# A change to a kernel

A Trainium2 kernel in Tile. Each change is traced through the code before it is run; then its result is given, and at the end why.

## The inputs

From the reference program:

~~~python
D_MODEL = 1024
BATCH = 1
SEQ = 256
DEPTH = 2
CHUNK = 64
QBLOCK = 128
MIX_WIDTH = D_MODEL
HEAD_DIM = 64
CONV_WIDTH = MIX_WIDTH // 4
CONV_K = 3
ATT_WIDTH = (MIX_WIDTH - CONV_WIDTH) // 2
DSA_HEADS = ATT_WIDTH // HEAD_DIM
CHK_HEADS = ATT_WIDTH // HEAD_DIM
ROPE_DIM = HEAD_DIM // 4
ROPE_THETA = 500000.0
IDX_HEADS = 8
IDX_DIM = 32
IDX_ROPE_DIM = IDX_DIM // 4
TOPK_MAX = 256
BAND_CHUNKS = 8
REL_CLIP = 128
REL_SIZE = (CHUNK - 1) + REL_CLIP + 1
MEM_LEN = 256
MEM_HEADS = 4
MEM_HEAD_DIM = D_MODEL // MEM_HEADS
D_FF = 4 * D_MODEL
LN_EPS = 1e-5
ALPHA = (2.0 * DEPTH) ** 0.25
BETA = (8.0 * DEPTH) ** -0.25
IN_SIZES = (CONV_WIDTH, CONV_WIDTH, CONV_WIDTH,
            DSA_HEADS * HEAD_DIM, HEAD_DIM, HEAD_DIM,
            IDX_HEADS * IDX_DIM, IDX_DIM, IDX_HEADS,
            CHK_HEADS * HEAD_DIM, CHK_HEADS * HEAD_DIM, CHK_HEADS * HEAD_DIM)
IN_WIDTH = sum(IN_SIZES)
DEPTH_2 = 4
N_MIXERS = 3
PLE_DIM = 256
EPS = 1e-6
N_NORMS = 5
RET_HEADS = 4
def setup_inputs(seed=0):
    out = dict(first_inputs(seed))
    for name, value in second_inputs(seed + 1).items():
        if name != "x":
            out[name + "_2"] = value
    return out
def setup_inputs(seed=0):
    import zlib
    import numpy as np
    out = dict(_drawn_inputs(seed))
    spreads = {}
    factors = {'gm_ln_b_2': 8.0}
    for name, (base, spread) in spreads.items():
        noise = np.random.default_rng([zlib.crc32(name.encode()), seed]).standard_normal(out[name].shape)
        drawn = base * np.exp(spread * noise) if base else spread * noise
        out[name] = __import__('jax').numpy.asarray(drawn.astype(out[name].dtype))
    for name, factor in factors.items():
        out[name] = (out[name] * factor).astype(out[name].dtype)
    return out
~~~

## The kernel

This version passes the check below. Parts that the changes do not touch are left out, as marked.

~~~python
import math
from contextlib import ExitStack
import concourse.bass as bass
import concourse.tile as tile
from concourse import mybir
from concourse._compat import with_exitstack
F32 = mybir.dt.float32
F32R = mybir.dt.float32r
I32 = mybir.dt.int32
AF = mybir.ActivationFunctionType
ALU = mybir.AluOpType
AX = mybir.AxisListType
P = 128
D = 1024
ALPHA = 4.0 ** 0.25
IALPHA = 1.0 / ALPHA
LN_EPS = 1e-5
EPS = 1e-6
NEG = -1e30
LAG = 2
STEPS = 1
LAGS = {"A": 1, "B": 1, "cq": 1, "ck": 1, "cv": 1, "F": 1, "H": 1, "mo": 4, "ff1": 4, "ff2": 3,
        "rq": 4, "rk": 4, "rv": 1, "rg": 1, "dq": 1, "dk": 1, "dv": 1, "gv": 3, "gu": 1,
        "fg": 5, "fu": 5, "fo": 4, "pg": 5}
SPLIT_AHEAD = 1
LOAD_AHEAD = 6
WBUFS = 14
DEFER = (1, 1, 1, 1, 1, 1, 1, 1)
MKV = {(0, 0): "M", (0, 1): "M", (0, 2): "M", (0, 3): (0, 0), (1, 0): (0, 2), (1, 1): "M", (1, 2): "M", (1, 3): (1, 0)}
PU = "tr"
RBUFS = 5
BANKS = {"pj": ("pj", 2), "tr": ("tr", 2), "acc": ("pa{t}", 2), "at": ("pa{t}", 2)}
EB = ("E", 2)
ETB = ("ET", 2)
XBUFS = 4
BACK, CUT = 1, 3
HI_ENG = "s"
LO_ENG = "v"
CB_W = 2 * 2 * 128 + 4 + 4 + 4 * 128
# ... lines 40 to 47 left out
):
    nc = tc.nc
    V, S, G, T = nc.vector, nc.scalar, nc.gpsimd, nc.tensor
    const = ctx.enter_context(tc.tile_pool(name="const", bufs=1))
    wr = ctx.enter_context(tc.tile_pool(name="wr", bufs=RBUFS))
    wp = ctx.enter_context(tc.tile_pool(name="wp", bufs=WBUFS))
    sb = ctx.enter_context(tc.tile_pool(name="sb", bufs=1))
    sm = ctx.enter_context(tc.tile_pool(name="sm", bufs=2))
    ps = ctx.enter_context(tc.tile_pool(name="ps", bufs=2, space=bass.MemoryType.PSUM))
    dr = ctx.enter_context(tc.tile_pool(name="dr", bufs=XBUFS, space=bass.MemoryType.DRAM))
    tiles = {}
    shared = {}
    def order_of(n):
        seq = [("in", 0)]
        for j in range(1, n):
            seq.append(("in", j))
            if j < n - 2:
                seq.append(("out", j - 1))
        return seq + [("out", j) for j in range(max(n - 3, 0), n)]
    plan = []
    def colblock(key, mat, c0, n, gain=None):
        v = mat.rearrange("(k p) n -> p k n", p=P)
        for i in range(4):
            plan.append((key + (i,), "w", [P, 2, n], v[:, 2 * i:2 * i + 2, c0:c0 + n],
                         gain and (gain[0], gain[1], 2 * i)))
    def rowblock(key, mat, kts):
        v = mat.rearrange("(k p) n -> p k n", p=P)
        for i, k in enumerate(kts):
            plan.append((key + (i,), "w", [P, 1, D], v[:, k:k + 1, :], None))
    def aux(key, tag, shape, src):
        plan.append((key, tag, shape, src, None))
    def bcast_row(ap2d):
        n = ap2d.shape[-1]
        return ap2d.broadcast(0, P) if hasattr(ap2d, "broadcast") else ap2d.partition_broadcast(P)
    def memory_blocks(l, pos):
        return [j for j in range(4) if MKV[l, j] == pos]
    def fill(l, which):
        for m in range(2):
            for j in memory_blocks(m, (l, which)):
                colblock(("mkv", m, j), w_mkv[m], 512 * j, 512)
    MIXG = [("A", 1152, 424), ("B", 768, 384), ("cq", 1576, 384), ("ck", 1960, 384),
            ("cv", 2344, 384), ("F", 0, 512), ("H", 512, 256)]
    MIXK = [0, 1, 5, 6, 7, 2, 3, 4]
# ... lines 91 to 119 left out
    FG = [(512 * j, min(512, 2816 - 512 * j)) for j in range(6)]
    for i in range(4):
        if i % 3 == 0:
# ... lines 123 to 127 left out
            for what, h in order_of(4):
                if what == "in":
                    colblock(("rv", i, h), ret_in[r], 2048 + 512 * h, 512, (i, 0))
                    colblock(("rg", i, h), ret_in[r], 4096 + 512 * h, 512, (i, 0))
                else:
# ... lines 133 to 172 left out
    BUFS = {"big8": 2, "grow": 1, "kv": 4}
    def load(limit):
        while state["load"] < len(plan) and wnum[plan[state["load"]][0]] <= limit:
# ... lines 176 to 178 left out
            if tag == "w":
                t_ = wr.tile([P, 1024], F32, tag="wraw", name=nm)
# ... lines 181 to 183 left out
            else:
                t_ = sb.tile(shape, F32, tag=tag, name=nm, bufs=BUFS[tag])
                nc.sync.dma_start(t_, src)
                tiles[key] = t_
    def split(limit):
        while state["split"] < len(weights) and state["split"] <= limit:
# ... lines 190 to 197 left out
            for i in range(2):
                h_ = wp.tile([P, 512], F32R, tag="wh", name="wh")[:, :step]
                l_ = wp.tile([P, 512], F32R, tag="wl", name="wl")[:, :step]
                r_ = raw[:, i * step:(i + 1) * step]
                tiles[key].append((h_, l_))
                if gain:
                    gc = ngc[:, gain[0], gain[1], gain[2] + i:gain[2] + i + 1]
                    if he == "s":
                        S.activation(h_, r_, AF.Copy, scale=gc)
                    else:
                        V.tensor_scalar(out=h_, in0=r_, scalar1=gc, scalar2=None, op0=ALU.mult)
                    V.scalar_tensor_tensor(out=l_, in0=r_, scalar=gc, in1=h_.bitcast(F32), op0=ALU.mult,
                                           op1=ALU.subtract)
                else:
                    copy(he, h_, r_)
                    (V if le == "v" else G).tensor_tensor(out=l_, in0=r_, in1=h_.bitcast(F32), op=ALU.subtract)
    def load_rows(src, t, tag):
        r = []
        for h in range(2):
            a = sb.tile([P, 512], F32, tag=f"{tag}{t}", name="row", bufs=2)
            nc.sync.dma_start(a, src[t * P:(t + 1) * P, 512 * h:512 * h + 512])
            r.append(a)
        return r
    tab = const.tile([P, P + 8], F32, name="tab")
# ... lines 222 to 227 left out
    pos_i = const.tile([P, 2], I32, name="pos_i")
    nc.sync.dma_start(pos_i, positions.rearrange("o (t p) -> p (o t)", p=P))
    lnc = const.tile([P, 2, 3, 2, 8], F32, name="lnc")
    ngc = const.tile([P, 4, 3, 8], F32, name="ngc")
    gbs = const.tile([P, 8], F32, name="gbs")
    cwc = const.tile([P, 2, 2, 3], F32, name="cwc")
    def load_columns():
        nc.sync.dma_start(lnc, ln_cols)
        with nc.allow_non_contiguous_dma(reason="a few words a partition"):
            for l in range(2):
                for c in range(2):
                    nc.sync.dma_start(cwc[:, l, c, :], conv_w[l, :, c * P:(c + 1) * P].rearrange("j p -> p j"))
        nc.sync.dma_start(ngc, ng_cols)
        nc.sync.dma_start(gbs, gm_bs)
    identr = const.tile([P, P], F32R, name="identr")
    V.tensor_copy(identr, ident)
    mhalf = const.tile([P, 1], F32, name="mhalf")
    G.memset(mhalf, -0.5)
    def bank(kind, t, shape, nm):
        tag, n = BANKS[kind]
        return ps.tile(shape, F32, tag=tag.format(t=t), name=nm, bufs=n)
    def transpose4(t, srcs, nm, kind="tr"):
        p = bank(kind, t, [P, 4, P], nm)
        for i, s in enumerate(srcs):
            T.transpose(p[:, i, :], s, ident)
        return p
    def copy(eng, o, i):
        if eng == "s":
            S.copy(o, i)
        else:
            V.tensor_copy(o, i)
    def rsqrt(dst, var_eps):
        G.tensor_tensor(out=dst, in0=var_eps, in1=mhalf, op=ALU.pow)
    def small(shape, nm):
        return sm.tile(shape, F32, tag=nm, name=nm,
                       bufs=1 if nm[:-1] in ("rope", "bn", "gst", "dex") else 2)
    class Parts:
        def __init__(self):
            self.banks = []
        def hi(self, k):
            return self.banks[k // 4][0][:, k % 4, :]
        def lo(self, k):
            return self.banks[k // 4][1][:, k % 4, :]
    def newbank(t):
        return tuple(sb.tile([P, 4, P], F32R, tag=f"h{t}", name=f"part{t}", bufs=8) for _ in range(2))
    def cut(bank, sl, src, scale=1.0, rows=slice(0, P), hi_eng="s"):
        hi, lo = bank[0][rows, sl, :], bank[1][rows, sl, :]
        if scale == 1.0:
            copy(hi_eng, hi, src)
            V.tensor_tensor(out=lo, in0=src, in1=hi.bitcast(F32), op=ALU.subtract)
        else:
            S.activation(hi, src, AF.Copy, scale=scale)
            V.scalar_tensor_tensor(out=lo, in0=src, scalar=scale, in1=hi.bitcast(F32), op0=ALU.mult,
                                   op1=ALU.subtract)
    def mm3(outs, xh, xl, ws, start, stop):
        n = len(outs)
        for a, b, s0, s1 in ((xh, 0, start, False), (xh, 1, False, False), (xl, 0, False, stop)):
            for i in range(n):
                T.matmul(outs[i], a, ws[i][b], start=s0, stop=s1)
# ... lines 287 to 289 left out
    def flush(t):
        while later[t]:
            later[t].pop(0)()
        for d in due[t]:
            d[0] -= 1
        while due[t] and due[t][0][0] <= 0:
            due[t].pop(0)[1]()
        for _ in range(STEPS):
            if behind[t] and next(behind[t][0], True):
                behind[t].pop(0)
    def drain(t):
        while behind[t]:
            if next(behind[t][0], True):
                behind[t].pop(0)
    def defer(t, on, fn):
        if on:
            later[t].append(fn)
        else:
            fn()
    def trip(t, src, nkk):
        w = 32 * nkk
        xt = sb.tile([P, 512], F32, tag=ETB[0].format(t=t), name="xt", bufs=ETB[1])[:, :4 * w]
        V.transpose(xt.rearrange("p (q k a) -> p q k a", q=4, a=32), src.rearrange("p (k q a) -> p q k a", q=4, a=32))
        d_ = dr.tile([4, 32, 4, P], F32, tag=f"xd{t}", name="xd")
        dv = d_.rearrange("q a i e -> (q a i e)")[0:P * 4 * w].rearrange("(q a i e) -> q a i e", q=4, a=32, i=4)
        for i in range(4):
            nc.sync.dma_start(dv[:, :, i, :].rearrange("q a e -> a q e"),
                              xt[32 * i:32 * i + 32, :].rearrange("a (q e) -> a q e", q=4))
        return dv.rearrange("q a i e -> (q a) (i e)")
    def put_off(t, n, f):
        due[t].append([n, f])
        due[t].sort(key=lambda d: d[0])
    def turn_to(t, src, nkk, dst):
        back = trip(t, src, nkk)
        if len(dst.shape) == 3:
            put_off(t, BACK, lambda: nc.sync.dma_start(src, back))
            put_off(t, CUT, lambda: S.copy(dst.rearrange("p k (i b) -> p k i b", b=32),
                                           src.rearrange("p (i k b) -> p k i b", i=4, b=32)))
        else:
            put_off(t, BACK, lambda: nc.sync.dma_start(dst.rearrange("p i k b -> p (i k b)"), back))
    def turn_by_dma(t, src, nkk, parts, j, square=None, at=CUT):
# ... lines 331 to 333 left out
        def fin():
            bank = parts.banks[j] = newbank(t)
            zv = z.rearrange("p (i k b) -> p k i b", i=4, k=nkk)
            hi, lo = (x[:, 0:nkk, :].rearrange("p k (i b) -> p k i b", i=4) for x in bank)
            if square:
                f = sb.tile([P, 4, P], F32, tag=f"tq{t}", name="ffT", bufs=2)
                S.activation(f[:, 0:nkk, :].rearrange("p k (i b) -> p k i b", i=4), zv, AF.Square, scale=square)
                cut(bank, slice(0, nkk), f[:, 0:nkk, :])
            else:
                S.copy(hi, zv)
                V.tensor_tensor(out=lo, in0=zv, in1=hi.bitcast(F32), op=ALU.subtract)
        put_off(t, at, fin)
    def proj(t, xT, key, n, kind="pj"):
        p = bank(kind, t, [P, 512], "pj")
        for i in range(4):
            w = yield key + (i,)
            for kk in range(2):
                k = 2 * i + kk
                mm3([p[:, :n]], xT.hi(k), xT.lo(k), [w[kk]], k == 0, k == 7)
            flush(t)
        return p
    def newacc(t):
        return [bank("acc", t, [P, 512], f"acc{h}") for h in range(2)]
    def outproj(t, acc, key, nk, xT, k0, first, last, res=None):
        for i in range(nk):
# ... lines 359 to 361 left out
            if last and i == nk - 1:
                for h in range(2):
                    mm3(acc[h:h + 1], xT.hi(k), xT.lo(k), ws[h:h + 1], first and i == 0, True)
            else:
                mm3(acc, xT.hi(k), xT.lo(k), ws, first and i == 0, False)
            if res is not None and i == 0:
                for kk in range(8):
# ... lines 369 to 372 left out
    PI = math.pi
    TWO_PI = 2 * PI
# ... lines 375 to 380 left out
    MAGIC = 1.5 * 2.0 ** 23
    c16 = const.tile([P, 2, 16], F32, name="c16")
    s16 = const.tile([P, 2, 16], F32, name="s16")
    c8 = const.tile([P, 2, 8], F32, name="c8")
    s8 = const.tile([P, 2, 8], F32, name="s8")
    def rotary_tables():
        posf = const.tile([P, 2], F32, name="posf")
        V.tensor_copy(posf, pos_i)
        tmp = sb.tile([P, 4, 2, 8], F32, tag=EB[0].format(t=0), name="angles", bufs=EB[1])
        ang, kq, khi, angc = (tmp[:, i] for i in range(4))
        for t in range(2):
            V.tensor_scalar(out=ang[:, t, :], in0=freq, scalar1=posf[:, t:t + 1], scalar2=None, op0=ALU.mult)
        def rnd(dst, src, scale):
            V.tensor_scalar(out=dst, in0=src, scalar1=scale, scalar2=MAGIC, op0=ALU.mult, op1=ALU.add)
            V.tensor_scalar(out=dst, in0=dst, scalar1=-MAGIC, scalar2=None, op0=ALU.add)
        def flat(a):
            return a.rearrange("p t f -> p (t f)")
        def madd(dst, a, c, b):
            V.scalar_tensor_tensor(out=flat(dst), in0=flat(a), scalar=c, in1=flat(b), op0=ALU.mult, op1=ALU.add)
        rnd(kq, ang, 1.0 / TWO_PI)
        rnd(khi, kq, 2.0 ** -12)
        V.tensor_scalar(out=khi, in0=khi, scalar1=2.0 ** 12, scalar2=None, op0=ALU.mult)
        V.tensor_tensor(out=kq, in0=kq, in1=khi, op=ALU.subtract)
        for pc in pieces:
            madd(ang, khi, -pc, ang)
# ... lines 406 to 409 left out
        V.tensor_scalar(out=angc, in0=ang, scalar1=PI / 2, scalar2=None, op0=ALU.add)
        V.tensor_scalar(out=kq, in0=angc, scalar1=PI, scalar2=-TWO_PI, op0=ALU.is_gt, op1=ALU.mult)
        V.tensor_tensor(out=angc, in0=angc, in1=kq, op=ALU.add)
        LIM = 3.1415925
# ... lines 414 to 418 left out
        V.tensor_scalar(out=s16[:, :, 0:8], in0=s16[:, :, 8:16], scalar1=-1.0, scalar2=None, op0=ALU.mult)
# ... lines 420 to 422 left out
    def rope(v, nh, half, c, s, t):
        a = small([P, 9, 16], "ropea")[:, :nh, :2 * half]
        b = small([P, 9, 16], "ropeb")[:, :nh, :2 * half]
        cbx = c[:, t:t + 1, :].to_broadcast([P, nh, 2 * half])
        V.tensor_tensor(out=a, in0=v[:, :, 0:2 * half], in1=cbx, op=ALU.mult)
        V.tensor_tensor(out=b[:, :, 0:half], in0=v[:, :, half:2 * half],
                        in1=s[:, t:t + 1, 0:half].to_broadcast([P, nh, half]), op=ALU.mult)
        V.tensor_tensor(out=b[:, :, half:], in0=v[:, :, 0:half],
                        in1=s[:, t:t + 1, half:].to_broadcast([P, nh, half]), op=ALU.mult)
        V.tensor_tensor(out=v[:, :, 0:2 * half], in0=a, in1=b, op=ALU.add)
    def softmax_bank(t, src, nh, nkt, sums=None, maxs=None, normalise=True, e=None):
        nm_ = maxs if maxs is not None else small([P, 4], f"nmx{t}")[:, :nh]
        V.tensor_reduce(out=nm_, in_=src, axis=AX.X, op=ALU.max, negate=True)
        su = sums if sums is not None else small([P, 4], f"sume{t}")[:, :nh]
        if e is None:
            e = sb.tile([P, 512], F32, tag=EB[0].format(t=t), name="E", bufs=EB[1])
# ... lines 439 to 449 left out
    def turn_bank(t, e, nh):
        pt = transpose4(t, [e[:, i * P:(i + 1) * P] for i in range(4)], "ptp", "at")
        et = sb.tile([P, 4, P], F32, tag=ETB[0].format(t=t), name="ET", bufs=ETB[1])
        return pt, et, et.rearrange("p (h k) q -> p h k q", h=nh)
    def transposed(t, rows, hi_eng="s"):
        xT = Parts()
        for b in range(2):
            p = transpose4(t, [rows[b][:, i * P:(i + 1) * P] for i in range(4)], "xTp")
            xT.banks.append(newbank(t))
            cut(xT.banks[b], slice(0, 4), p, hi_eng=hi_eng)
        return xT
    def layer_norm(t, l, which, acc, last):
# ... lines 462 to 465 left out
        V.bn_aggr(out=mv, in_=st_)
        ve = small([P, 1], f"ve{t}")
        V.tensor_scalar(out=ve, in0=mv[:, 1:2], scalar1=LN_EPS / ALPHA ** 2, scalar2=None, op0=ALU.add)
        rs = small([P, 1], f"rs{t}")
        rsqrt(rs, ve)
        if last:
            h_ = sb.tile([P, D], F32, tag=f"x{t}", name=f"x{t}")
            gb = tiles[("lnGB",)]
            for h in range(2):
                sl = slice(512 * h, 512 * h + 512)
                V.tensor_scalar(out=h_[:, sl], in0=acc[h], scalar1=mv[:, 0:1], scalar2=rs[:, 0:1],
                                op0=ALU.subtract, op1=ALU.mult)
                V.tensor_tensor(out=h_[:, sl], in0=h_[:, sl], in1=gb[:, 0, sl], op=ALU.mult)
                V.tensor_tensor(out=h_[:, sl], in0=h_[:, sl], in1=gb[:, 1, sl], op=ALU.add)
            return h_
        nm = small([P, 1], f"nm{t}")
        V.scalar_tensor_tensor(out=nm, in0=mv[:, 0:1], scalar=-1.0, in1=rs, op0=ALU.mult, op1=ALU.mult)
        xT = Parts()
        for h in range(2):
            z = sb.tile([P, 512], F32, tag=f"rA{t}", name="z", bufs=2)
            xf = sb.tile([P, 4, P], F32, tag=f"rB{t}", name="xf", bufs=2)
            p = bank("tr", t, [P, 4, P], "xTp")
            xT.banks.append(newbank(t))
            for c in range(2):
                sl = slice(256 * c, 256 * c + 256)
                if c:
                    S.activation(z[:, sl], acc[h][:, sl], AF.Identity, bias=nm[:, 0:1], scale=rs[:, 0:1])
                else:
                    V.tensor_scalar(out=z[:, sl], in0=acc[h][:, sl], scalar1=mv[:, 0:1], scalar2=rs[:, 0:1],
                                    op0=ALU.subtract, op1=ALU.mult)
                for i in (2 * c, 2 * c + 1):
                    k = 4 * h + i
# ... lines 498 to 502 left out
    def rms_scale(t, srcs, nm):
        ms = small([P, 2], f"ms{t}")
        for b in range(2):
            jk = sb.tile([P, 512], F32, tag=f"rA{t}", name="junk", bufs=2)
            S.activation(jk, srcs[b], AF.Square, scale=1.0 / 32.0, accum_out=ms[:, b:b + 1])
        me = small([P, 1], f"me{t}")
        V.scalar_tensor_tensor(out=me, in0=ms[:, 0:1], scalar=EPS, in1=ms[:, 1:2], op0=ALU.add, op1=ALU.add)
        rs = small([P, 1], f"{nm}{t}")
        rsqrt(rs, me)
        return rs
    def prenorm(t, h):
        hT = transposed(t, [h[:, 0:512], h[:, 512:1024]])
        rs = rms_scale(t, [h[:, 0:512], h[:, 512:1024]], "rsp")
        return hT, rs
    def postnorm(t, acc, h, i, which):
        gr = tiles[("ng", i, which)]
        zs = []
        rs = rms_scale(t, acc, "rsq")
        for b in range(2):
            z = sb.tile([P, 512], F32, tag=f"rB{t}", name="z", bufs=2)
            V.tensor_tensor(out=z, in0=acc[b], in1=gr[:, 512 * b:512 * b + 512], op=ALU.mult)
            zs.append(z)
        for b in range(2):
            sl = slice(512 * b, 512 * b + 512)
            V.scalar_tensor_tensor(out=h[:, sl], in0=zs[b], scalar=rs[:, 0:1], in1=h[:, sl],
                                   op0=ALU.mult, op1=ALU.add)
    def get2(key, shape, tag, bufs=1):
        if key not in shared:
            shared[key] = sb.tile(shape, F32, tag=tag, name="_".join(str(s) for s in key), bufs=bufs)
        return shared[key]
    memLo = sb.tile([P, 2, 8, P], F32R, tag="big8", name="memLo", bufs=2)
    memT = {}
    def memory_rows(t):
        rows = tiles[("memr", t)]
        m_ = Parts()
        mh = sb.tile([P, 8, P], F32R, tag=f"x{t}", name=f"memHi{t}")
        for b in range(2):
            p = transpose4(t, [rows[:, (4 * b + i) * P:(4 * b + i + 1) * P] for i in range(4)], "mTp")
            m_.banks.append((mh[:, 4 * b:4 * b + 4, :], memLo[:, t, 4 * b:4 * b + 4, :]))
            cut(m_.banks[b], slice(0, 4), p)
        memT[t] = m_
    def mixer(t, l, xT):
# ... lines 545 to 551 left out
        DQ = sb.tile([P, 512], F32, tag=f"rA{t}", name="DQ", bufs=2)
        I = sb.tile([P, 296], F32, tag=f"U{t}", name="I", bufs=3)
        S.copy(I, pA[:, 128:424])
        V.tensor_copy(DQ[:, 384:448], pA[:, 0:64])
        dv = get2(("dv", l, t), [P, 64], f"dv{t}")
        V.tensor_copy(dv, pA[:, 64:128])
        rope(I[:, 0:288].rearrange("p (h d) -> p h d", d=32), 9, 4, c8, s8, t)
        iws = small([P, 8], f"iws{t}")
        V.tensor_scalar(out=iws, in0=I[:, 288:296], scalar1=8.0 ** -0.5, scalar2=None, op0=ALU.mult)
        ik4 = sb.tile([P, 4, 32], F32, tag=f"rB{t}", name="ik4", bufs=2)
        V.tensor_copy(ik4, I[:, 256:288].rearrange("p (o d) -> p o d", o=1).to_broadcast([P, 4, 32]))
        p = transpose4(t, [I[:, 0:128], I[:, 128:256], ik4.rearrange("p a d -> p (a d)")], "iqp")
        iqT = sb.tile([P, 2, P], F32, tag=f"tq{t}", name="iqT", bufs=2)
        S.copy(iqT, p[:, 0:2, :])
        ikT = get2(("ikT", l), [P, 256], "ikT")
        S.copy(ikT[:, own], p[:, 2, :])
        pB = yield from proj(t, xT, ("B", l), 384)
        S.copy(DQ[:, 0:384], pB[:, 0:384])
        rope(DQ[:, 0:448].rearrange("p (h d) -> p h d", d=64), 7, 8, c16, s16, t)
        V.tensor_copy(DQ[:, 448:512], DQ[:, 384:448])
        p = transpose4(t, [DQ[:, i * P:(i + 1) * P] for i in range(4)], "dqp")
        dqT = sb.tile([P, 3, P], F32, tag=f"tq{t}", name="dqT", bufs=2)
        S.copy(dqT, p[:, 0:3, :])
        dkT = get2(("dkT", l), [P, 256], "dkT")
        S.copy(dkT[:, own], p[:, 3, :])
        score = sb.tile([P, 256], F32, tag=f"sc{t}", name="score")[:, :nk]
        for b0 in (0, 2):
# ... lines 579 to 583 left out
            for b in range(2):
                rv = sb.tile([P, 2, nk], F32, tag=EB[0].format(t=t), name="rl", bufs=EB[1])
                S.activation(rv, ips[b], AF.Relu)
                for i in range(2):
                    h = b0 + b + 4 * i
                    if h == 0:
                        V.tensor_scalar(out=score, in0=rv[:, i, :], scalar1=iws[:, 0:1], scalar2=None, op0=ALU.mult)
                    else:
                        V.scalar_tensor_tensor(out=score, in0=rv[:, i, :], scalar=iws[:, h:h + 1], in1=score,
                                               op0=ALU.mult, op1=ALU.add)
        G.memset(score[0:64, nk - 64:nk], -3e38)
# ... lines 595 to 598 left out
        V.tensor_scalar(out=score, in0=score, scalar1=-3.4e38, scalar2=NEG, op0=ALU.is_gt, op1=ALU.mult)
        def six_heads(qT, kT_of, vs, bias_of, place):
            for pair in ([[0, 2, 4], [1, 3, 5]],) if t == 0 else ([[0, 2], [1, 3]], [[4], [5]]):
# ... lines 602 to 609 left out
                for b, hs in enumerate(pair):
                    ss = sb.tile([P, 512], F32, tag=EB[0].format(t=t), name="ss", bufs=EB[1])
# ... lines 612 to 628 left out
                for b in range(2):
                    pt = transpose4(t, [es[b][:, i * P:(i + 1) * P] for i in range(n * nkt)], "ptp", "at")
                    et = sb.tile([P, 4, P], F32, tag=ETB[0].format(t=t), name="ET", bufs=ETB[1])
                    copy("s" if b else "v", et[:, :n * nkt, :], pt[:, :n * nkt, :])
                    turned.append((pt, et))
                yield
# ... lines 635 to 637 left out
                    for i, h in enumerate(hs):
                        for kt in range(nkt):
                            T.matmul(pt[r:r + 64, i, :], vs(kt, h), et[:, i * nkt + kt, :],
                                     start=(kt == 0), stop=(kt == nkt - 1))
                    i = 0
                    while i < n:
                        bk, c = place(hs[i] // 2)
                        m = 1
                        while i + m < n and place(hs[i + m] // 2) == (bk, c + m):
                            m += 1
                        cut(yT.banks[bk], slice(c, c + m), pt[r:r + 64, i:i + m, :], IALPHA, rows=slice(r, r + 64))
                        i += m
                yield
        pq = yield from proj(t, xT, ("cq", l), 384)
        cq = sb.tile([P, 512], F32, tag=f"rB{t}", name="cq", bufs=2)
        S.copy(cq[:, :384], pq[:, :384])
        cqT = sb.tile([P, 3, P], F32, tag=f"tq{t}", name="cqT", bufs=2)
        def turn(src, dst, nm):
            p = transpose4(t, [src[:, i * P:(i + 1) * P] for i in range(3)], nm)
            S.copy(dst, p[:, 0:3, :])
        defer(t, DEFER[6], lambda: turn(cq, cqT, "cqp"))
        if l == 0:
            defer(t, DEFER[6], lambda: memory_rows(t))
        pk = yield from proj(t, xT, ("ck", l), 384)
        ck = sb.tile([P, 512], F32, tag=f"rB{t}", name="ck", bufs=2)
        S.copy(ck[:, :384], pk[:, :384])
        ckT = get2(("ckT", l), [P, 3, 256], "kv", 4)
        defer(t, DEFER[6], lambda: turn(ck, ckT[:, :, own], "ckp"))
        behind[t].append(six_heads(dqT, lambda h, r: dkT[r:r + 64, :nk], lambda kt, h: shared[("dv", l, kt)],
                                   lambda hs: score.rearrange("p (o k) -> p o k", o=1).to_broadcast([P, len(hs), nk]),
                                   lambda j: divmod(5 + j, 4)))
        pv = yield from proj(t, xT, ("cv", l), 384)
        cv = get2(("cv", l, t), [P, 384], f"U{t}", 3)
        S.copy(cv, pv[:, :384])
        BT = tiles[("BT", l)]
        pF = yield from proj(t, xT, ("F", l), 512)
        cf = sb.tile([P, 512], F32, tag=f"rB{t}", name="cf", bufs=2)
        S.copy(cf, pF)
        behind[t].append(six_heads(cqT, lambda h, r: ckT[r:r + 64, h // 2, :nk],
                  lambda kt, h: shared[("cv", l, kt)][:, 64 * h:64 * h + 64],
                  lambda hs: BT[:, hs[0]:hs[-1] + 1:2, 256 - nk:256], lambda j: divmod(2 + j, 4)))
        pH = yield from proj(t, xT, ("H", l), 256)
        V.tensor_tensor(out=cf[:, 256:512], in0=cf[:, 256:512], in1=pH[:, 0:256], op=ALU.mult)
        cu = get2(("cu", l), [P, 772], "grow", 1)
        ut = cu[:, 0:516].rearrange("p (c n) -> p c n", c=2)
        gt = cu[:, 516:772].rearrange("p (c n) -> p c n", c=2)
        o = P * t
        def turn_conv():
            p = transpose4(t, [cf[:, i * P:(i + 1) * P] for i in range(4)], "ycp")
            if t == 0:
                G.memset(ut[:, :, 0:2], 0.0)
            S.copy(ut[:, :, o + 2:o + P + 2], p[:, 2:4, :])
            S.copy(gt, p[:, 0:2, :])
        def taps():
            y = cf[:, 0:256].rearrange("p (c n) -> p c n", c=2)
            for c in range(2):
                V.tensor_scalar(out=y[:, c, :], in0=ut[:, c, o:o + P], scalar1=cwc[:, l, c, 0:1], scalar2=None, op0=ALU.mult)
                for j in (1, 2):
                    V.scalar_tensor_tensor(out=y[:, c, :], in0=ut[:, c, o + j:o + P + j], scalar=cwc[:, l, c, j:j + 1],
                                           in1=y[:, c, :], op0=ALU.mult, op1=ALU.add)
            V.tensor_tensor(out=y, in0=y, in1=gt, op=ALU.mult)
            cut(yT.banks[0], slice(0, 2), y, IALPHA)
        due[t].append([1, turn_conv])
        due[t].append([2, taps])
        due[t].sort(key=lambda d: d[0])
        mems = memory_blocks(l, "M")
        for j in mems[:1]:
            yield from memory_block(t, l, j)
        for j in mems[1:]:
            yield from memory_block(t, l, j)
        drain(t)
        acc = newacc(t)
        yield from outproj(t, acc, ("mix", l), 8, yT, 0, True, True, xT)
        return acc
    def memory_block(t, l, j):
        own = slice(t * P, (t + 1) * P)
        p = yield from proj(t, memT[t], ("mkv", l, j), 512)
        if j < 2:
            r_ = sb.tile([P, 512], F32, tag=f"rB{t}", name="mk", bufs=2)
            S.copy(r_, p)
            kT = get2(("mkT", l, j), [P, 8, 4, 32], "kv", 4)
            turn_to(t, r_, 4, kT[:, 4 * t:4 * t + 4])
        else:
            vv = get2(("mv", l, t), [P, D], "kv", 4)
            S.copy(vv[:, 512 * (j - 2):512 * (j - 1)], p)
    def fillers(t, l, which):
        for m in range(2):
            for j in memory_blocks(m, (l, which)):
                yield from memory_block(t, m, j)
    def cross(t, l, xT):
        qT = []
        oT = Parts()
        for j in range(2):
            p = yield from proj(t, xT, ("mq", l, j), 512)
            q = sb.tile([P, 512], F32, tag=f"rA{t}", name="mqr", bufs=2)
            if j:
                V.tensor_scalar(out=q, in0=p, scalar1=0.0625, scalar2=None, op0=ALU.mult)
            else:
                S.mul(q, p, 0.0625)
            pt = transpose4(t, [q[:, i * P:(i + 1) * P] for i in range(4)], "mqp")
            qT.append(sb.tile([P, 4, P], F32, tag=f"tq{t}", name="mqT", bufs=2))
            copy("s" if j else "v", qT[j], pt)
        for b in range(2):
            kT = shared[("mkT", l, b)]
            sp = bank("at", t, [P, 2, 256], "msp")
            for i in range(2):
                for c in range(2):
                    T.matmul(sp[:, i, :].rearrange("p (i b) -> p i b", b=32), qT[b][:, 2 * i + c, :], kT[:, :, 2 * i + c, :],
                             start=(c == 0), stop=(c == 1))
            pt, et, ev = turn_bank(t, softmax_bank(t, sp, 2, 2), 2)
            copy("v", et, pt)
            o = pt
            for i in range(2):
                for c in range(2):
                    c0 = 512 * b + 256 * i + 128 * c
                    for kt in range(2):
                        T.matmul(o[:, 2 * i + c, :], shared[("mv", l, kt)][:, c0:c0 + P], ev[:, i, kt, :],
                                 start=(kt == 0), stop=(kt == 1))
            oT.banks.append(newbank(t))
            cut(oT.banks[b], slice(0, 4), o, IALPHA)
        acc = newacc(t)
        yield from outproj(t, acc, ("mo", l), 8, oT, 0, True, True, xT)
        return acc
    def mlp(t, l, xT):
        acc = newacc(t)
        fT = Parts()
        for what, j in order_of(8):
            if what == "in":
                p = yield from proj(t, xT, ("ff1", l, j), 512)
                r_ = sb.tile([P, 512], F32, tag=f"rA{t}", name="ffr", bufs=2)
                V.tensor_scalar(out=r_, in0=p, scalar1=0.0, scalar2=None, op0=ALU.max)
                fT.banks.append(None)
                turn_by_dma(t, r_, 4, fT, j, IALPHA ** 0.5)
            else:
                yield from outproj(t, acc, ("ff2", l, j), 4, fT, 4 * j, j == 0, j == 7, xT if j == 0 else None)
        return acc
    def scaled(t, rs, c, nm):
        r = small([P, 1], f"{nm}{t}")
        V.tensor_scalar(out=r, in0=rs, scalar1=c, scalar2=None, op0=ALU.mult)
        return r
    def retention(t, i, hT, rs):
        own = slice(t * P, (t + 1) * P)
        nt = t + 1
        rc_sb = tiles[("cb", i)]
        rcos = rc_sb[:, 0:256].rearrange("p (t f) -> p t f", t=2)
        rsin = rc_sb[:, 256:512].rearrange("p (t f) -> p t f", t=2)
        qdec = rc_sb[:, 512:516]
        kdec = rc_sb[:, 516:520]
        rmask = rc_sb[:, 520:1032].rearrange("p (h n) -> p h n", h=4)
        sq = small([P, 4], f"sq{t}")
        V.tensor_scalar(out=sq, in0=qdec, scalar1=rs[:, 0:1], scalar2=None, op0=ALU.mult)
        sk = scaled(t, rs, 1.0 / 16.0, "sk")
        hr = scaled(t, rs, 0.5, "hr")
        cbx = rcos[:, t:t + 1, :].to_broadcast([P, 4, P])
        sbx = rsin[:, t:t + 1, :].to_broadcast([P, 4, P])
        qT = [sb.tile([P, 4, 4, 32], F32, tag=f"tq{t}", name="rqT", bufs=2) for _ in range(2)]
        for nm in ("rq", "rk"):
            for j in range(2):
                p = yield from proj(t, hT, (nm, i, j), 512)
                xs = sb.tile([P, 4, P], F32, tag=f"rA{t}", name="rxs", bufs=2)
                xf = xs.rearrange("p a f -> p (a f)")
                if nm == "rq":
                    for k in range(2):
                        S.activation(xf[:, 256 * k:256 * k + 256], p[:, 256 * k:256 * k + 256], AF.Copy,
                                     scale=sq[:, 2 * j + k:2 * j + k + 1])
                else:
                    S.activation(xf, p, AF.Copy, scale=sk[:, 0:1])
                b = sb.tile([P, 4, P], F32, tag=f"rB{t}", name="rb", bufs=2)
                V.tensor_tensor(out=b, in0=xs, in1=sbx, op=ALU.mult)
                V.tensor_tensor(out=xs, in0=xs, in1=cbx, op=ALU.mult)
                xv = xs.rearrange("p (h c) f -> p h c f", c=2)
                bv = b.rearrange("p (h c) f -> p h c f", c=2)
                V.tensor_tensor(out=xv[:, :, 0, :], in0=xv[:, :, 0, :], in1=bv[:, :, 1, :], op=ALU.subtract)
                V.tensor_tensor(out=xv[:, :, 1, :], in0=xv[:, :, 1, :], in1=bv[:, :, 0, :], op=ALU.add)
                turn_to(t, xf, 4, qT[j] if nm == "rq" else get2(("rkT", i, j), [P, 2, 4, P], "kv", 4)[:, t])
        acc = newacc(t)
        oT = Parts()
        for what, h in order_of(4):
            if what == "in":
                p = yield from proj(t, hT, ("rv", i, h), 512)
                vv = get2(("rv", i, h, t), [P, 512], f"U{t}", 3)
                S.activation(vv, p, AF.Copy, scale=rs[:, 0:1])
                kT = shared[("rkT", i, h // 2)]
                sp = bank("tr", t, [P, 2, P], "rsp")
                for c in range(nt):
                    kt = t - c
                    for d in range(2):
                        f = 2 * (h % 2) + d
                        T.matmul(sp[:, c, :].rearrange("p (i b) -> p i b", b=32), kT[:, kt, f, :],
                                 qT[h // 2][:, :, f, :], start=(d == 0), stop=(d == 1))
                sm_ = sb.tile([P, 2, P], F32, tag=f"sc{t}", name="rsm")
                V.tensor_tensor(out=sm_[:, 0, :], in0=sp[:, 0, :], in1=rmask[:, h, :], op=ALU.mult)
                if t:
                    V.tensor_scalar(out=sm_[:, 1, :], in0=sp[:, 1, :], scalar1=kdec[:, h:h + 1], scalar2=None,
                                    op0=ALU.mult)
                pg = yield from proj(t, hT, ("rg", i, h), 512)
                th = sb.tile([P, 512], F32, tag=f"rA{t}", name="rth", bufs=2)
                S.activation(th, pg, AF.Tanh, scale=hr[:, 0:1])
                V.scalar_tensor_tensor(out=th, in0=th, scalar=1.0, in1=pg, op0=ALU.add, op1=ALU.mult)
                y = bank("tr", t, [P, 512], "ry")
                for c in range(nt):
                    T.matmul(y, sm_[:, c, :], shared[("rv", i, h, t - c)], start=(c == 0), stop=(c == nt - 1))
                o = sb.tile([P, 512], F32, tag=f"rB{t}", name="ro", bufs=2)
                ms = small([P, 1], f"rms{t}")
                S.activation(o, y, AF.Square, scale=1.0 / math.sqrt(512.0), accum_out=ms)
                V.tensor_scalar(out=ms, in0=ms, scalar1=EPS, scalar2=None, op0=ALU.add)
                rr = small([P, 1], f"rrr{t}")
                rsqrt(rr, ms)
                V.tensor_tensor(out=rr, in0=rr, in1=hr, op=ALU.mult)
                V.scalar_tensor_tensor(out=o, in0=y, scalar=rr[:, 0:1], in1=th, op0=ALU.mult, op1=ALU.mult)
                oT.banks.append(None)
                turn_by_dma(t, o, 4, oT, h)
            else:
                yield from outproj(t, acc, ("ro", i, h), 4, oT, 4 * h, h == 0, h == 3)
        return acc
    def dilated(t, hT, rs):
        own = slice(t * P, (t + 1) * P)
        nkt = t + 1
        nk = P * nkt
        hpb = 4 // nkt
        sq = scaled(t, rs, 0.125, "sk")
        oT = Parts()
        def attend(BT, qT, kT, vv, us, mx, sm_):
            firsts = [0, 1] if t == 0 else [0, 1, 4, 5]
            for b0 in range(0, len(firsts), 2):
                sps = [bank("at", t, [P, 512], "dsp").rearrange("p (h k) -> p h k", h=hpb) for _ in range(2)]
                for i in range(hpb):
                    for b in range(2):
                        h = firsts[b0 + b] + 2 * i
                        r = 64 * (h % 2)
                        T.matmul(sps[b][:, i, :].rearrange("p (i b) -> p i b", b=32), qT[r:r + 64, h // 2, :],
                                 kT[r:r + 64, 0:4 * nkt, h // 2, :], start=True, stop=True)
                sls = [slice(h0, h0 + 2 * hpb - 1, 2) for h0 in firsts[b0:b0 + 2]]
                es = []
                for b in range(2):
                    ss = sb.tile([P, 512], F32, tag=EB[0].format(t=t), name="ss", bufs=EB[1])
                    ssv = ss.rearrange("p (h k) -> p h k", h=hpb)
                    V.tensor_tensor(out=ssv, in0=sps[b], in1=BT[:, sls[b], 256 - nk:256], op=ALU.add)
                    es.append(softmax_bank(t, ssv, hpb, nkt, sums=sm_[:, sls[b]], maxs=mx[:, sls[b]],
                                           normalise=False, e=ss))
                yield
                turned = []
                for b in range(2):
                    turned.append(turn_bank(t, es[b], hpb))
                    copy("s" if b else "v", turned[b][1], turned[b][0])
                yield
                for b, (pt, et, ev) in enumerate(turned):
                    for i in range(hpb):
                        h = firsts[b0 + b] + 2 * i
                        for kt in range(nkt):
                            T.matmul(pt[:, i, 0:64], ev[:, i, kt, :], vv[:, kt, 64 * h:64 * h + 64],
                                     start=(kt == 0), stop=(kt == nkt - 1))
                    copy("v" if b else "s", us[:, sls[b], :], pt[:, 0:hpb, 0:64])
                yield
        def join(hf, U, mall, sall):
            mn = small([P, 8], f"dmn{t}")
            V.tensor_tensor(out=mn, in0=mall[:, 0, :], in1=mall[:, 1, :], op=ALU.min)
            V.tensor_tensor(out=mn, in0=mn, in1=mall[:, 2, :], op=ALU.min)
            V.tensor_tensor(out=mall, in0=mn.rearrange("p (o h) -> p o h", o=1).to_broadcast([P, 3, 8]),
                            in1=mall, op=ALU.subtract)
            eall = small([P, 3, 8], f"dex{t}")
            S.activation(eall, mall, AF.Exp)
            V.tensor_tensor(out=sall, in0=sall, in1=eall, op=ALU.mult)
            den = small([P, 8], f"dden{t}")
            V.tensor_tensor(out=den, in0=sall[:, 0, :], in1=sall[:, 1, :], op=ALU.add)
            V.tensor_tensor(out=den, in0=den, in1=sall[:, 2, :], op=ALU.add)
            V.reciprocal(den, den)
            V.tensor_tensor(out=eall, in0=eall, in1=den.rearrange("p (o h) -> p o h", o=1).to_broadcast([P, 3, 8]),
                            op=ALU.mult)
            for g in range(3):
                V.tensor_tensor(out=U[g], in0=U[g],
                                in1=eall[:, g, :].rearrange("p (h o) -> p h o", o=1).to_broadcast([P, 8, 64]),
                                op=ALU.mult)
                if g:
                    V.tensor_tensor(out=U[0], in0=U[0], in1=U[g], op=ALU.add)
            uf = U[0].rearrange("p h d -> p (h d)")
            yield
            pt = transpose4(t, [uf[:, k * P:(k + 1) * P] for k in range(4)], "dop")
            oT.banks.append(newbank(t))
            cut(oT.banks[hf], slice(0, 4), pt)
        for hf in range(2):
            U = []
            mall = small([P, 3, 8], f"dmx{t}")
            sall = small([P, 3, 8], f"dsm{t}")
            for g in range(3):
                p = yield from proj(t, hT, ("dq", hf, g), 512)
                r_ = sb.tile([P, 512], F32, tag=f"rA{t}", name="dqr", bufs=2)
                S.activation(r_, p, AF.Copy, scale=sq[:, 0:1])
                qT = sb.tile([P, 4, P], F32, tag=f"tq{t}", name="ddqT", bufs=2)
                turn_to(t, r_, 4, qT)
                p = yield from proj(t, hT, ("dk", hf, g), 512)
                r_ = sb.tile([P, 512], F32, tag=f"rB{t}", name="dkr", bufs=2)
                S.activation(r_, p, AF.Copy, scale=rs[:, 0:1])
                kT = get2(("ddkT", hf, g), [P, 8, 4, 32], "kv", 4)
                turn_to(t, r_, 4, kT[:, 4 * t:4 * t + 4])
                p = yield from proj(t, hT, ("dv", hf, g), 512)
                vv = get2(("ddv", hf, g), [P, 2, 512], "kv", 4)
                S.activation(vv[:, t, :], p, AF.Copy, scale=rs[:, 0:1])
                us = sb.tile([P, 8, 64], F32, tag=f"U{t}", name="dUs", bufs=3)
                U.append(us)
                behind[t].append(attend(tiles[("db", hf, g)], qT, kT, vv, us, mall[:, g, :], sall[:, g, :]))
            behind[t].append(join(hf, U, mall, sall))
        drain(t)
        acc = newacc(t)
        for hf in range(2):
            yield from outproj(t, acc, ("do", hf), 4, oT, 4 * hf, hf == 0, hf == 1)
        return acc
    def gmlp(t, hT, rs):
        if t == 0:
            ws = tiles[("gws",)]
            G.affine_select(out=ws, in_=ws, pattern=[[0, 8], [-1, P]], compare_op=ALU.is_ge, fill=0.0, base=0,
                            channel_multiplier=1)
            wsT = sb.tile([P, 8, P], F32, tag="kv", name="wsT", bufs=4)
            for b in range(2):
                pt = transpose4(t, [ws[:, 4 * b + k, :] for k in range(4)], "wsp")
                V.tensor_copy(wsT[:, 4 * b:4 * b + 4, :], pt)
            shared["wsT"] = wsT
        wsT = shared["wsT"]
        st_ = small([P, 4, 6], f"gst{t}")
        vs = []
        for j in range(4):
            p = yield from proj(t, hT, ("gv", j), 512)
            tag, nb = (f"U{t}", 3) if j < 3 else (EB[0].format(t=t), EB[1])
            v = sb.tile([P, 512], F32, tag=tag, name="gvr", bufs=nb)
            S.activation(v, p, AF.Gelu, scale=rs[:, 0:1])
            V.bn_stats(out=st_[:, j, :], in_=v)
            vs.append(v)
        mv = small([P, 2], f"mv{t}")
        V.bn_aggr(out=mv, in_=st_)
        ve = small([P, 1], f"ve{t}")
        V.tensor_scalar(out=ve, in0=mv[:, 1:2], scalar1=EPS, scalar2=None, op0=ALU.add)
        r2 = small([P, 1], f"rs{t}")
        rsqrt(r2, ve)
        gg, gb = tiles[("gmg",)], tiles[("gmb",)]
        for j in range(4):
            sl = slice(512 * j, 512 * j + 512)
            V.tensor_scalar(out=vs[j], in0=vs[j], scalar1=mv[:, 0:1], scalar2=r2[:, 0:1],
                            op0=ALU.subtract, op1=ALU.mult)
            V.tensor_tensor(out=vs[j], in0=vs[j], in1=gg[:, sl], op=ALU.mult)
            (V if j == 0 else G).tensor_tensor(out=vs[j], in0=vs[j], in1=gb[:, sl], op=ALU.add)
        acc = newacc(t)
        oT = Parts()
        for what, j in order_of(4):
            if what == "in":
                p = yield from proj(t, hT, ("gu", j), 512)
                u = sb.tile([P, 512], F32, tag=f"rA{t}", name="gur", bufs=2)
                S.activation(u, p, AF.Gelu, scale=rs[:, 0:1])
                sp = bank("tr", t, [P, 2, 256], "gsp")
                o = sb.tile([P, 512], F32, tag=f"rB{t}", name="gor", bufs=2)
                for k in range(2):
                    g = 2 * j + k
                    T.matmul(sp[:, k, :], wsT[:, g, :], vs[j][:, 256 * k:256 * k + 256], start=True, stop=True)
                for k in range(2):
                    g = 2 * j + k
                    V.scalar_tensor_tensor(out=o[:, 256 * k:256 * k + 256], in0=sp[:, k, :], scalar=gbs[:, g:g + 1],
                                           in1=u[:, 256 * k:256 * k + 256], op0=ALU.add, op1=ALU.mult)
                oT.banks.append(None)
                turn_by_dma(t, o, 4, oT, j)
            else:
                yield from outproj(t, acc, ("go", j), 4, oT, 4 * j, j == 0, j == 3)
        return acc
    def swiglu(t, i, hT, rs):
        hr = scaled(t, rs, 0.5, "hr")
        sc = small([P, 1], f"fsc{t}")
        V.tensor_tensor(out=sc, in0=rs, in1=hr, op=ALU.mult)
        acc = newacc(t)
        fT = Parts()
        pT = shared[("pT", i, t)] = Parts()
        pT.banks.append(None)
        for what, j in order_of(6):
            if (what, j) == ("in", 3):
                pr = sb.tile([P, 256], F32, tag=f"sc{t}", name="pr")
                nc.sync.dma_start(pr, p2[i, t * P:(t + 1) * P, :])
            if (what, j) == ("in", 4):
                turn_by_dma(t, pr, 2, pT, 0, at=18)
            if what == "in":
                n = FG[j][1]
                nkk = n // P
                pg = yield from proj(t, hT, ("fg", i, j), n)
                th = sb.tile([P, 512], F32, tag=f"rA{t}", name="fth", bufs=2)[:, :n]
                S.activation(th, pg[:, :n], AF.Tanh, scale=hr[:, 0:1])
                V.scalar_tensor_tensor(out=th, in0=th, scalar=1.0, in1=pg[:, :n], op0=ALU.add, op1=ALU.mult)
                pu = yield from proj(t, hT, ("fu", i, j), n, PU)
                f = sb.tile([P, 512], F32, tag=f"rB{t}", name="ffu", bufs=2)[:, :n]
# ... lines 1022 to 1027 left out
    def embedding(t, i):
        pT = shared.pop(("pT", i, t))
        pp = [bank("pj", t, [P, 512], "pep") for _ in range(2)]
        yield from outproj(t, pp, ("pp", i), 2, pT, 0, True, True)
        e = []
        for h in range(2):
            e.append(sb.tile([P, 512], F32, tag=f"tq{t}", name="embh", bufs=2))
            S.activation(e[h], pp[h], AF.Copy, scale=0.5)
        return e
    def gate(t, i, hT, rs, e, h):
        hr = scaled(t, rs, 0.5, "hr")
        for j in range(2):
            p = yield from proj(t, hT, ("pg", i, j), 512)
            th = sb.tile([P, 512], F32, tag=f"rA{t}", name="pth", bufs=2)
            S.activation(th, p, AF.Tanh, scale=hr[:, 0:1])
            sl = slice(512 * j, 512 * j + 512)
            V.scalar_tensor_tensor(out=th, in0=th, scalar=1.0, in1=e[j], op0=ALU.add, op1=ALU.mult)
            V.tensor_tensor(out=h[:, sl], in0=h[:, sl], in1=th, op=ALU.add)
            if i == 3:
                nc.sync.dma_start(out[t * P:(t + 1) * P, sl], h[:, sl])
# ... lines 1048 to 1079 left out
    def step(t, n):
        assert want[t] == order[n], (want[t], order[n])
        want[t] = gens[t].send(tiles[order[n]]) if n + 1 < len(order) else _finish(gens[t], tiles[order[n]])
# ... lines 1083 to 1097 left out
def _finish(gen, value):
    try:
        gen.send(value)
    except StopIteration:
        return None
    raise AssertionError("more blocks asked for than planned")
def _constants():
# ... lines 1105 to 1107 left out
    ca = np.concatenate([np.eye(P, dtype=f), np.tile(freq, (P, 1))], 1)
# ... lines 1109 to 1120 left out
def _bucket():
    import numpy as np
    f = np.float32
    dist = np.arange(256)
    d = np.maximum(dist, 1).astype(f)
    large = 16 + (np.log(d / f(16)) / f(math.log(2048 / 16)) * f(16)).astype(np.int32)
    return np.where(dist < 16, dist, np.minimum(large, 31))
# ... lines 1128 to 1169 left out
def kernel(**inputs):
# ... lines 1171 to 1177 left out
    for name, a in _layout({k: _np.asarray(v) for k, v in inputs.items()}).items():
        a = _np.ascontiguousarray(a)
        arrays[f"in_{name}_dram"] = a
        args[name] = nc.dram_tensor(f"in_{name}_dram", a.shape, _mybir.dt.from_np(a.dtype), kind="ExternalInput").ap()
    out = nc.dram_tensor("out_0_dram", (256, D), _mybir.dt.float32, kind="ExternalOutput").ap()
# ... lines 1183 to 1187 left out
~~~

## The check

Each version is built for the chip and then run in the instruction-level simulator with its race detector on. The run must end, and the outputs must be finite and agree with the reference within bounds. A version can fail by a data race, a semaphore race, a deadlock, NaN or inf, wrong values, a read of memory that it has not written, or a refusal by the build. The simulator fills memory that was never written with NaN and refuses most reads of bytes that still belong to an earlier tile. Tile gives a tile its slot at its first write; tiles of one tag take their slots in the order in which the code first writes them, while other ready work may be reordered; a deadlock over slots is found when the kernel is built.

## Change 1, to the kernel above

~~~diff
--- before.py
+++ after.py
@@ -815,8 +815,12 @@
         for what, h in order_of(4):
             if what == "in":
                 p = yield from proj(t, hT, ("rv", i, h), 512)
-                vv = get2(("rv", i, h, t), [P, 512], f"U{t}", 3)
-                S.activation(vv, p, AF.Copy, scale=rs[:, 0:1])
+                vh = sb.tile([P, 512], F32R, tag=f"U{t}", name="rvh", bufs=3)
+                vl = sb.tile([P, 512], F32R, tag=EB[0].format(t=t), name="rvl", bufs=EB[1])
+                shared[("rv", i, h, t)] = (vh, vl)
+                S.activation(vh, p, AF.Copy, scale=rs[:, 0:1])
+                V.scalar_tensor_tensor(out=vl, in0=p, scalar=rs[:, 0:1], in1=vh.bitcast(F32), op0=ALU.mult,
+                                       op1=ALU.subtract)
                 kT = shared[("rkT", i, h // 2)]
                 sp = bank("tr", t, [P, 2, P], "rsp")
                 for c in range(nt):
@@ -830,13 +834,17 @@
                 if t:
                     V.tensor_scalar(out=sm_[:, 1, :], in0=sp[:, 1, :], scalar1=kdec[:, h:h + 1], scalar2=None,
                                     op0=ALU.mult)
+                sp_ = sb.tile([P, 2, 2, P], F32R, tag=f"U{t}", name="rsp2", bufs=3)
+                S.copy(sp_[:, 0, 0:nt, :], sm_[:, 0:nt, :])
+                V.tensor_tensor(out=sp_[:, 1, 0:nt, :], in0=sm_[:, 0:nt, :], in1=sp_[:, 0, 0:nt, :].bitcast(F32),
+                                op=ALU.subtract)
                 pg = yield from proj(t, hT, ("rg", i, h), 512)
                 th = sb.tile([P, 512], F32, tag=f"rA{t}", name="rth", bufs=2)
                 S.activation(th, pg, AF.Tanh, scale=hr[:, 0:1])
                 V.scalar_tensor_tensor(out=th, in0=th, scalar=1.0, in1=pg, op0=ALU.add, op1=ALU.mult)
                 y = bank("tr", t, [P, 512], "ry")
                 for c in range(nt):
-                    T.matmul(y, sm_[:, c, :], shared[("rv", i, h, t - c)], start=(c == 0), stop=(c == nt - 1))
+                    mm3([y], sp_[:, 0, c, :], sp_[:, 1, c, :], [shared[("rv", i, h, t - c)]], c == 0, c == nt - 1)
                 o = sb.tile([P, 512], F32, tag=f"rB{t}", name="ro", bufs=2)
                 ms = small([P, 1], f"rms{t}")
                 S.activation(o, y, AF.Square, scale=1.0 / math.sqrt(512.0), accum_out=ms)
~~~

### Trace

1. The hunks in order, without judgement.
- Hunk 1 drops `get2(("rv", i, h, t), [P, 512], f"U{t}", 3)` and its one Activation. It adds `vh` (F32R, tag `U{t}`, 3 slots), `vl` (F32R, tag `EB[0].format(t=t)`, 2 slots), an entry `shared[("rv", i, h, t)] = (vh, vl)`, a ScalarE write of `vh` and a VectorE write of `vl`, both from PSUM `p`.
- Hunk 2 adds `sp_` (F32R, [P, 2, 2, P], tag `U{t}`, 3 slots), a ScalarE copy from `sm_` and a VectorE subtract.
- Hunk 2 also replaces the plain FP32 matmul into `y` by `mm3` over `sp_` halves and the tuple in `shared`.

2. Tag names first. `EB = ("E", 2)` holds no `{t}`, so `EB[0].format(t=t)` is "E" for both threads, and two slots serve t=0 and t=1 together. `U{t}` does hold t, so there are three slots for each thread. A [P, 512] F32R tile is 2048 bytes a partition. `sp_` is 2*2*128 = 512 words, also 2048 bytes. "E" already carries [P, 512] tiles (`ss`, `gvr`), and `U{t}` does too (`gvr`, `dUs`). No tag grows, so space is unchanged.

3. Who reads `shared[("rv", ...)]` as a plain tile? The one printed reader is the changed matmul, which now gives `[shared[("rv", i, h, t - c)]]` as `ws`. In `mm3`, `ws[i][b]` with i=0 gives `vh` for b=0 and `vl` for b=1. The local `vv` has no later use in `retention`. For t=1, c=1 the key is ("rv", i, h, 0), set by thread 0 after its rv block; the shared weight order has thread 1 follow thread 0, with `LAGS` "rv" and "rg" both 1. The key exists.

4. The two "E" slots, by hand. `order_of(4)` gives in0, in1, out0, in2, in3, out1, out2, out3. Each "in" takes four rv quarters and four rg quarters.
- h=0: vl(0,t0) takes slot 0 and vl(0,t1) takes slot 1.
- h=1: vl(1,t0) is the third tile and needs one of the two slots. The last readers of vl(0,t0) are y(0,t0) and y(0,t1), and vl(0,t1) is read by y(0,t1).
- y(0,t1) is written in the code order after thread 1 has its fourth rg quarter. vl(1,t0) comes only after thread 0 has four more rv quarters.

Could thread 1 be so far behind that y(0,t1) comes after vl(1,t0)? The unit of the lag sits in left-out lines. A weight quarter uses two `wh` tiles and two `wl` tiles, and `WBUFS = 14` holds seven quarters, which matches lags up to 5 with `SPLIT_AHEAD` 1 when the unit is quarters. With lag 1, thread 1 ends rg of h=0 about three quarters before thread 0 ends rv of h=1. y(0,t1) then comes first, and the slot is free by work earlier in the order.

5. The middle and last trips of "E". vl(1,t1) takes the other slot, whose last reader is y(0,t1), already written. Between h=1 and h=2 lies out0 with four row blocks, which only adds distance. vl(3,t0) needs the slot of vl(2,t0) or vl(2,t1), the same distance as in step 4. vl(3,t1) is read by y(3,t1), with nothing after it in this function that needs a slot before that.

6. Do other "E" users mix in? In `retention` the transposes go through `trip`, whose tile has tag "ET", another tag. The printed lines of `prenorm`, `postnorm` and `rms_scale` use `rA`/`rB`, and the printed parts of `swiglu` use `rA`, `rB` and `sc`. `dilated`, `gmlp` and `mixer` use "E" in their own phases. The tag of `z` in `turn_by_dma` is left out and cannot be settled here; the printed lines show no "E" claim there.

7. The three `U{t}` slots. Sequence for one thread: vh0, sp0, vh1, sp1, vh2, sp2, vh3, sp3.
- sp1 for t0 needs one free slot, and even vh(0,t0) is done by then: readers y(0,t0) and y(0,t1). sp1 is written after rv of h=1 in thread 0, and y(0,t1) comes earlier by step 4.
- vh2 needs one more, and sp0 is done too: reader y(0,t).
- sp2 needs one more, and even vh1 is done by then: reader y(1,t1) for t0, with out0 and rv of h=2 in between.
- sp3 needs one more, and even vh2 is done by then: reader y(2,t1), again about three quarters earlier.

Every release lies behind the claim, so no cycle arises in this tag.

8. Is everything read also written? `vh` and `vl` are written over all 512 columns. For t=0, nt=1: `sp_[:, 0, 0:1, :]` and `sp_[:, 1, 0:1, :]` are written, and the matmul reads c=0 only. For t=1, nt=2: both c are written from `sm_[:, 0:2, :]`, where `sm_[:, 1, :]` is set under `if t:`. No NaN word enters.

9. Operand rules. `vl` reads `p` from PSUM and `vh` from SBUF. The Trainium skill's PSUM page says a VectorE instruction may take one tensor from PSUM, and this takes one. `scalar=rs[:, 0:1]` is a per-partition scalar. Outputs are 4-byte, in SBUF. All operands start at partition 0, so no quadrant mismatch arises. ScalarE and VectorE both read bank `p`; the same page warns that simultaneous reads in one bank collide. Here `vl` needs `vh` as `in1`, so VectorE runs after the ScalarE read ends: a true data dependency that Tile puts a wait on.

10. The matmul group. For t=1: c=0 gives hi*hi with start True, hi*lo, lo*hi with stop False; c=1 gives three with start False, the last with stop True. For t=0 the single trip starts and stops. Output `y` is 512 FP32 words, exactly one bank, on all partitions. Stationary operands are [128, 128] and moving [128, 512], both F32R, so dtypes agree. Nothing else writes that bank while the group is open: `y` is its own tile of tag "tr".

Orientation: previously `sm_[:, c, :]` was stationary and rv moving; `mm3` passes `a` (from `sp_`) second and `ws` third. The roles are the same.

11. Values. `vh` is `p*rs` rounded to F32R and `vl` is `p*rs - vh`; `sp_` splits `sm_` likewise. The sum drops only lo*lo, the form every projection uses through `cut` and `mm3`. The result then goes through `Square` and the normalisation, which does not enlarge a relative error of that size. kdec and the mask are already in `sm_`, so nothing is applied twice or lost.

12. Neighbours. `sm_` has one slot in `sc{t}`; its readers are now the copy and the subtract, which end before the matmul, so it frees earlier. The `pj` bank of `p` is held for one more VectorE read, and that read waits on the `vl` slot. By step 4 the slot frees through y(h,t1), whose own rg bank was claimed before it in the order, so `pj` closes no circle.

13. Weighing. No fault follows from the printed lines. The riskiest new access is `vl` in the two "E" slots shared by both threads, with thread 1 still reading thread 0's tile; it is closed by the lag of 1 against the four rg quarters and four rv quarters between. The residue is the left-out thread driver and the tag of `z`. The forecast is that the version builds, runs to the end and agrees with the reference.

Verdict before the run: it passes the check (chance of passing: 83 in 100).

### Result

The version passed the check. It also gave the right result on a Trainium2 chip.

## Why change 1 passed

A near version deadlocked:

~~~text
DeadlockException: Deadlock detected!
Tile ng_0_1_12680 (needed by I-12681, InstDMACopy from kernel.py::186) is waiting for a slot of tag 'grow' of pool 'sb' (bufs=1); all of that tag's slots are held by ng_0_0_10807.
Tile rsp2_9674 (needed by I-9675, InstTensorCopy from kernel.py::838) is waiting for a slot of tag 'E' of pool 'sb' (bufs=2); all of that tag's slots are held by rvl_9621, rvl_9663.
Tile pj_9893 (needed by I-9914, InstMatmult from kernel.py::286) is waiting for a slot of tag 'pj' (without tag= or offset=, a tile's tag is its name) of pool 'ps' (bufs=2); all of that tag's slots are held by pj_9760, pj_9815.
[cut]
~~~

From that version to this one:

~~~diff
--- before.py
+++ after.py
@@ -835,5 +835,5 @@
                     V.tensor_scalar(out=sm_[:, 1, :], in0=sp[:, 1, :], scalar1=kdec[:, h:h + 1], scalar2=None,
                                     op0=ALU.mult)
-                sp_ = sb.tile([P, 2, 2, P], F32R, tag=EB[0].format(t=t), name="rsp2", bufs=EB[1])
+                sp_ = sb.tile([P, 2, 2, P], F32R, tag=f"U{t}", name="rsp2", bufs=3)
                 S.copy(sp_[:, 0, 0:nt, :], sm_[:, 0:nt, :])
                 V.tensor_tensor(out=sp_[:, 1, 0:nt, :], in0=sm_[:, 0:nt, :], in1=sp_[:, 0, 0:nt, :].bitcast(F32),
~~~

The tight place is tag "E". `EB = ("E", 2)` has no `{t}`, so both threads share two slots.

When thread 1 writes `y`, nt is 2, and `shared[("rv", i, h, t - c)]` names both threads' tuples. That one accumulation needs `vl` of thread 0 and `vl` of thread 1 together: two "E" tiles, exactly the two slots. The passing version keeps the third operand outside, by `tag=f"U{t}", name="rsp2", bufs=3`. There each thread needs only `vh` and `sp_`, in three slots of its own.

The near version put `sp_` in "E" as well. Thread 1's `y` then needed three tiles of a two-slot tag. The message shows it: `rsp2_9674`, for the copy in `S.copy(sp_[:, 0, 0:nt, :]`, waits while `rvl_9621` and `rvl_9663` hold both slots. Those two free only after thread 1's `y`, which needs `sp_`. That the two are the threads' `vl` tiles of one h is likely; the message does not name threads. The "pj" and "grow" entries are likely knock-on waits.

The deciding rule, a slot stays held until its tile's last reader, comes from Tile and shows in the message.

The trace in hindsight. Steps 4 and 7 decided it: step 4 names y(0,t0) and y(0,t1) as the last readers of thread 0's `vl`, and step 7 counts the three `U{t}` slots. What the trace left unsaid is that thread 1's `y` holds both "E" slots at once, with no spare. Steps 3 and 4 rested on the left-out thread driver for the lag and its unit, and step 6 on the left-out tag of `z`; the pass shows that neither breaks this version, without showing the lag's unit. The right result on the chip bears out step 11 for the inputs run.

To carry over. When a change adds tiles to a tag that both threads share, count the tiles which one instruction group must hold at once, the other thread's included, against that tag's `bufs`.
